# A change to a kernel

A Trainium2 kernel in Tile for eight cores. Each change is traced through the code before it is run; then its result is given, and at the end why.

## The inputs

From the reference program:

~~~python
D_MODEL = 2048
BATCH = 1
SEQ = 512
DEPTH = 1
CHUNK = 64
D_MIX = D_MODEL
SB_HEADS = 8
SB_HEAD_DIM = 128
SB_WIDTH = SB_HEADS * SB_HEAD_DIM
SB_BLOCK = 128
SG_GROUPS = 8
SG_WIDTH = D_MIX - SB_WIDTH
SG_GROUP_DIM = SG_WIDTH // SG_GROUPS
SG_BLOCK = 128
IN_WIDTH = 3 * SB_WIDTH + 2 * SG_WIDTH
PEER_HEADS = 8
PEER_N_KEYS = 128
PEER_N_EXPERTS = PEER_N_KEYS * PEER_N_KEYS
PEER_KEY_DIM = 128
PEER_TOPK = 16
PEER_TOKEN_BLOCK = 128
RMS_EPS = 1e-6
kernel_name = 'hybrid_stickbreak_gmlp_peer'
_drawn_inputs = setup_float32
def setup_float32(seed: int = 0) -> dict:
    key = jax.random.key(0)
    ks = jax.random.split(key, 16)
    f32 = jnp.float32
    nrm = lambda k, shape, scale: jax.random.normal(k, shape, f32) * scale
    gain = lambda k, shape: 1.0 + 0.02 * jax.random.normal(k, shape, f32)
    return {
        'x': jax.random.normal(ks[0], (BATCH, SEQ, D_MODEL), f32),
        'norm_mix': gain(ks[1], (DEPTH, D_MODEL)),
        'w_in': nrm(ks[2], (DEPTH, D_MODEL, IN_WIDTH), D_MODEL ** -0.5),
        'q_norm': gain(ks[3], (DEPTH, SB_HEAD_DIM)),
        'k_norm': gain(ks[4], (DEPTH, SB_HEAD_DIM)),
        'sg_norm': gain(ks[5], (DEPTH, SG_GROUPS, SG_GROUP_DIM)),
        'sg_w': nrm(ks[6], (DEPTH, SG_GROUPS, SG_BLOCK, SG_BLOCK), SG_BLOCK ** -0.5),
        'sg_b': 1.0 + 0.1 * jax.random.normal(ks[7], (DEPTH, SG_GROUPS, SG_BLOCK), f32),
        'out_norm_sb': gain(ks[8], (DEPTH, SB_WIDTH)),
        'out_norm_sg': gain(ks[9], (DEPTH, SG_WIDTH)),
        'w_out': nrm(ks[10], (DEPTH, D_MIX, D_MODEL), D_MIX ** -0.5),
        'norm_ffn': gain(ks[11], (DEPTH, D_MODEL)),
        'peer_w_query': nrm(ks[12], (DEPTH, D_MODEL, PEER_HEADS * 2 * PEER_KEY_DIM), D_MODEL ** -0.5),
        'peer_sub_keys': nrm(ks[13], (DEPTH, 2, PEER_N_KEYS, PEER_KEY_DIM), PEER_KEY_DIM ** -0.5),
        'peer_u': nrm(ks[14], (DEPTH, PEER_N_EXPERTS, D_MODEL), D_MODEL ** -0.5),
        'peer_v': nrm(ks[15], (DEPTH, PEER_N_EXPERTS, D_MODEL), PEER_HEADS ** -0.5),
    }
def setup_float32(seed=0):
    import zlib
    import numpy as np
    out = dict(_drawn_inputs(seed))
    spreads = {}
    factors = {'q_norm': 5.451,
     'k_norm': 5.368,
     'sg_norm': 4.2,
     'out_norm_sb': 3.449,
     'out_norm_sg': 3.451,
     'norm_ffn': 3.034}
    for name, (base, spread) in spreads.items():
        noise = np.random.default_rng([zlib.crc32(name.encode()), seed]).standard_normal(out[name].shape)
        drawn = base * np.exp(spread * noise) if base else spread * noise
        out[name] = __import__('jax').numpy.asarray(drawn.astype(out[name].dtype))
    for name, factor in factors.items():
        out[name] = (out[name] * factor).astype(out[name].dtype)
    return out
def setup_inputs():
    return {k: jnp.asarray(v).astype(jnp.bfloat16) for k, v in setup_float32(0).items()}
~~~

## The kernel

This version passes the check below. Parts that the changes do not touch are left out, as marked.

~~~python
from contextlib import ExitStack
import concourse.bass as bass
from concourse import mybir
from concourse.masks import make_identity
BF = mybir.dt.bfloat16
F32 = mybir.dt.float32
U32 = mybir.dt.uint32
AF = mybir.ActivationFunctionType
ALU = mybir.AluOpType
AX = mybir.AxisListType
GROUPS = [list(range(8))]
EPS = 1e-6
NEG = -3.0e38
KB = 1024
# ... lines 15 to 27 left out
def kernel(tc, ins, outs):
    nc = tc.nc
    out = outs[0]
    with ExitStack() as es:
        const = es.enter_context(tc.sbuf_pool(name="const", bufs=1))
        uvp = es.enter_context(tc.sbuf_pool(name="uvp", bufs=1))
        ph = es.enter_context(tc.sbuf_pool(name="ph", bufs=1))
        small = es.enter_context(tc.sbuf_pool(name="small", bufs=1))
        psb = es.enter_context(tc.psum_pool(name="psb", bufs=5))
        pst = es.enter_context(tc.psum_pool(name="pst", bufs=1))
        psu = es.enter_context(tc.psum_pool(name="psu", bufs=2))
        es.enter_context(tc.manual_schedule(engines={ET.PE, ET.DVE, ET.Activation}))
        def big(name):
            return psb.tile([128, 512], F32, name=name, tag="big")
        def tpb(name):
            return pst.tile([128, 1024], BF, name=name, tag="tp")
        def tpf(name):
            return pst.tile([128, 512], F32, name=name, tag="tp")
        def utp(name):
            return psu.tile([128, 1024], BF, name=name, tag="utp")
        def sm(shape, name, dt=F32):
            return small.tile(shape, dt, name=name, tag=name)
        pid = nc.sync.partition_id()
        xt = [ph.tile([128, 4, 512], BF, name=f"x{c}", offset=c * 4 * KB) for c in range(4)]
        prow = const.tile([16, 128], BF, name="prow")
        prowq = const.tile([2, 128], BF, name="prowq")
        prows = const.tile([3, 128], BF, name="prows")
# ... lines 55 to 57 left out
        for c in range(4):
            w_c = ph.tile([128, 4, 640], BF, name=f"win{c}", offset=40 * KB + c * 5 * KB)
            win.append(w_c)
        def load_w(c, s):
            src = wn[0, c * 512:(c + 1) * 512, bass.ds(pid * 128 + s * 1024, 128)]
            nc.sync.dma_start(out=win[c][:, :, s * 128:(s + 1) * 128], in_=src.rearrange("(k p) c -> p k c", p=128))
# ... lines 64 to 72 left out
        nc.sync.dma_start(out=prows[0:1, :], in_=ins["sg_norm"][0, :, :])
        nc.sync.dma_start(out=prows[1:2, :], in_=ins["out_norm_sb"][:, :])
        nc.sync.dma_start(out=prows[2:3, :], in_=ins["out_norm_sg"][:, :])
        nfrow = const.tile([1, 256], BF, name="nfrow")
        nc.sync.dma_start(out=nfrow[:].rearrange("o (a w) -> o a w", a=4),
                          in_=ins["norm_ffn"].rearrange("o (a w) -> o a w", a=4)[:, :, bass.ds(pid * 64, 64)])
        sgb = const.tile([1, 128], BF, name="sgb")
        nc.sync.dma_start(out=sgb[:], in_=ins["sg_b"][0, :, :])
        sgw = const.tile([128, 128], BF, name="sgw")
        nc.sync.dma_start(out=sgw[:], in_=ins["sg_w"][0, 0, :, :])
        skey = const.tile([128, 2, 128], BF, name="skey")
        nc.sync.dma_start(out=skey[:], in_=ins["peer_sub_keys"][0].rearrange("s n k -> n s k"))
        x_own = const.tile([128, 4, 256], BF, name="x_own")
# ... lines 86 to 88 left out
        zsel = const.tile([128, 15], F32, name="zsel")
        warm = const.tile([128, 512], BF, name="warm")
# ... lines 91 to 93 left out
        omask = const.tile([128, 8], F32, name="omask")
        nc.sync.dma_start(out=omask[:], in_=zsel[:, bass.ds(7 - pid, 8)])
        ident = const.tile([128, 128], BF, name="ident")
        make_identity(nc, ident[:])
        identf = const.tile([128, 128], F32, name="identf")
        make_identity(nc, identf[:])
        ones = const.tile([128, 128], BF, name="ones")
        nc.gpsimd.memset(ones[:], 1.0)
        onesf = const.tile([128, 128], F32, name="onesf")
        nc.gpsimd.memset(onesf[:], 1.0)
        negones = const.tile([128, 128], BF, name="negones")
        nc.gpsimd.memset(negones[:], -1.0)
        negtri = const.tile([128, 128], BF, name="negtri")
        nc.gpsimd.affine_select(out=negtri[:], in_=negones[:], pattern=[[-1, 128]], compare_op=ALU.is_ge,
                                fill=0.0, base=0, channel_multiplier=1)
        zeros = const.tile([128, 128], BF, name="zeros")
        nc.gpsimd.memset(zeros[:], 0.0)
        maskneg = const.tile([128, 128], BF, name="maskneg")
        nc.gpsimd.affine_select(out=maskneg[:], in_=zeros[:], pattern=[[1, 128]], compare_op=ALU.is_gt,
# ... lines 113 to 118 stand in the diff
        iota16 = const.tile([128, 16, 64], BF, name="iota16")
# ... lines 120 to 127 stand in the diff
            nc.vector.tensor_tensor(out=pay[:, o + n:o + 2 * n], in0=src, in1=pay[:, o:o + n], op=ALU.subtract)
        def sumhilo(dst, allv, o=512, n=4):
            v = allv[:, :, o:o + 2 * n].rearrange("p r (h t) -> p t h r", h=2)
            nc.vector.tensor_reduce(out=dst, in_=v, axis=AX.XY, op=ALU.add)
        wP = tpf("wP")
        for _ in range(7):
            nc.tensor.matmul(wP[:], warm[:, 0:128], warm[:], start=True, stop=True)
        gp = tpb("gp")
        nc.tensor.transpose(gp[:, 0:16], prow[0:16, :], ident[0:16, 0:16])
        gmix = const.tile([128, 16], F32, name="gmix")
        nc.vector.tensor_copy(gmix[:], gp[:, 0:16])
        ssx = sm([128, 16], "ssx")
        rsx = sm([128, 4], "rsx")
        junk = ph.tile([128, 512], BF, name="junk", offset=20 * KB)
        junk2 = ph.tile([128, 512], BF, name="junk2", offset=22 * KB)
        hT = ph.tile([128, 16, 512], BF, name="hT", offset=24 * KB)
        qP = big("qP")
        kP = big("kP")
        def xtr(c):
            for t in range(4):
                acc = ssx[:, c * 4 + t:c * 4 + t + 1]
                if t % 2 == 0:
                    nc.vector.scalar_tensor_tensor(out=junk2[:], in0=xt[c][:, t, :], scalar=1.0, in1=xt[c][:, t, :],
                                                   op0=ALU.mult, op1=ALU.mult, accum_out=acc)
                else:
                    nc.scalar.activation(junk[:], xt[c][:, t, :], AF.Square, accum_out=acc)
            for e in range(2):
                tp = utp(f"xT{c}{e}")
                for k in range(2):
                    for t in range(4):
                        nc.tensor.transpose(tp[:, k * 512 + t * 128:k * 512 + t * 128 + 128],
                                            xt[c][:, t, (e * 2 + k) * 128:(e * 2 + k + 1) * 128], ident[:])
                for k in range(2):
                    kt = c * 4 + e * 2 + k
                    if e == 0:
                        nc.vector.tensor_scalar(out=hT[:, kt, :], in0=tp[:, k * 512:(k + 1) * 512],
                                                scalar1=gmix[:, kt:kt + 1], scalar2=None, op0=ALU.mult)
                    else:
                        nc.scalar.activation(hT[:, kt, :], tp[:, k * 512:(k + 1) * 512], AF.Copy,
                                             scale=gmix[:, kt:kt + 1])
        def xmm(c, s_, p):
            for k in range(4):
                kt = c * 4 + k
                nc.tensor.matmul(p[:], win[c][:, k, s_ * 128:(s_ + 1) * 128], hT[:, kt, :], start=kt == 0, stop=kt == 15)
        xtr(0)
        for c in range(4):
            xmm(c, 0, qP)
            if c < 3:
# ... lines 176 to 182 stand in the diff
                dg = pool(f"{name}dg{t}")
                nc.vector.tensor_scalar(out=dg[:], in0=identf[:], scalar1=col[:, t:t + 1], scalar2=None, op0=ALU.mult)
                nc.tensor.matmul(p[:, t * 128:(t + 1) * 128], onesf[:], dg[:], start=True, stop=True)
            nc.vector.tensor_copy(dst, p[:, 0:n * 128])
        def uvt(name, slot):
            return uvp.tile([128, 2048], BF, name=name, offset=slot * 4 * KB)
        US = (0, 1, 2, 3, 4, 3, 4, 0, 1, 18, 19, 3, 4, 5, 6, 2)
        UT = (7, 8, 9, 10, 11, 12, 13, 14, 15, 16, 7, 8, 9, 10, 11, 12)
        VT = (17, 0, 1, 18, 13, 19, 3, 14, 4, 5, 6, 2, 15, 16, 7, 8)
# ... lines 192 to 195 left out
        def load_u(g, eng=nc.sync):
            us[g] = uvt(f"us{g}", US[g])
            src = ins["peer_u"][0, g * 128:(g + 1) * 128, :].rearrange("(m j) (a f) -> a j m f", m=4, a=4)
            dst = us[g][:].rearrange("p (m f) -> p m f", m=4)
            for a in range(4):
                eng.dma_start(out=dst[a * 32:(a + 1) * 32, :, :], in_=src[a])
        def utrans(*gs):
            for g in gs:
                ut[g] = uvt(f"ut{g}", UT[g])
                nc.vector.transpose(ut[g][:].bitcast(U32).rearrange("p (b m j) -> p b m j", b=8, m=4),
                                    us[g][:].bitcast(U32).rearrange("p (m b u) -> p b m u", m=4, b=8))
# ... lines 207 to 223 left out
        def keep_warm(n):
            for _ in range(n):
                wk_ = utp("wk")
                nc.tensor.matmul(wk_[:].bitcast(F32), warm[:, 0:128], warm[:], start=True, stop=True)
        def wcol(kt, s, n=1):
            return win[kt // 4][:, kt % 4, s * 128:(s + n) * 128]
        with tc.sbuf_pool(name="att", bufs=1) as att:
            def projT(s_, name, kts_=range(16), p=None):
                p = p or big(name)
                for kt in kts_:
                    nc.tensor.matmul(p[:], wcol(kt, s_), hT[:, kt, :], start=kt == 0, stop=kt == 15)
                return p
            def projt(s_, name, ts=(0, 1, 2, 3), p=None):
                p = p or big(name)
                for t in ts:
                    for kt in range(16):
# ... lines 240 to 291 stand in the diff
            zv = [z0[:, 0:512], z13[:, 0:384], z2[:, 0:256], z13[:, 384:512]]
            grp = [(z13, 512), (z0, 512), (z2, 256)]
            for j in (3, 1, 0, 2):
# ... lines 295 to 310 stand in the diff
            def nabs(i):
                z_, n = grp[i]
                ab[i] = ph.tile([128, n], F32, name=f"ab{i}", offset=i * 2 * KB)
                nc.scalar.activation(ab[i][:], z_[:, 0:n], AF.Abs)
                nc.scalar.activation(ab[i][:], ab[i][:], AF.Exp, scale=-1.0)
                nc.scalar.activation(ab[i][:], ab[i][:], AF.Ln, bias=1.0)
            def softp(i):
                z_, n = grp[i]
                f = ph.tile([128, n], F32, name=f"sp{i}", offset=6 * KB + i * 2 * KB)
                nc.vector.scalar_tensor_tensor(out=f[:], in0=z_[:, 0:n], scalar=0.0, in1=ab[i][:],
                                               op0=ALU.max, op1=ALU.add)
                sph[i] = att.tile([128, n], BF, name=f"sph{i}")
                spl[i] = att.tile([128, n], BF, name=f"spl{i}")
                nc.vector.tensor_copy(sph[i][:], f[:])
# ... lines 325 to 368 stand in the diff
            def mass(j):
                n = 512 - 128 * j
                z_ = zv[j]
                for jj in range(3, j, -1):
                    for p in range(2):
                        nc.tensor.matmul(z_[:, 128 * (jj - j):n], negones[:], hv[jj][p], start=False, stop=False,
# ... lines 375 to 404 stand in the diff
                ag = [(ysg_all, pay_sg), (ysb_all[0], sb[0][0]), (ysb_all[1], sb[1][0])]
                inc = [cc.remote_dma_broadcast_einops(d[:], p_[:], remote_sem=sem, repeat="R p f -> S p R f")
# ... lines 407 to 413 stand in the diff
            def ystat(rs, allv, n):
                sumhilo(rs, allv, n, n // 128)
                rstd_act(rs, rs, 1.0 / 1024)
            rs_sg = sm([128, 4], "rssg")
            rs_sb = sm([128, 4], "rssb")
            x1t = ph.tile([128, 4, 256], F32, name="x1t", offset=24 * KB)
            x1 = const.tile([128, 4, 256], BF, name="x1")
            ss2 = sm([128, 4], "ss2")
            xP = [None] * 4
# ... lines 423 to 426 left out
            def sg_mm(t):
                xP[t] = big(f"xP{t}")
# ... lines 429 to 431 left out
            def sg_el(t):
                nc.vector.scalar_tensor_tensor(out=x1t[:, t, :], in0=xP[t][:, 0:256], scalar=rs_sg[:, t:t + 1],
                                               in1=x_own[:, t, :], op0=ALU.mult, op1=ALU.add)
# ... lines 435 to 438 left out
            def x1_el(t):
                x1f[t] = ph.tile([128, 256], F32, name=f"x1f{t}", offset=28 * KB + t * KB)
                nc.vector.scalar_tensor_tensor(out=x1f[t][:], in0=xP[t][:, 256:512], scalar=rs_sb[:, t:t + 1],
                                               in1=x1t[:, t, :], op0=ALU.mult, op1=ALU.add)
                xg = ph.tile([128, 256], BF, name=f"xg{t}", offset=32 * KB + t * 512)
                nc.vector.tensor_tensor(out=xg[:], in0=x1f[t][:], in1=bB[:, 128:384], op=ALU.mult)
                xgs[t] = xg
                jk = ph.tile([128, 256], BF, name=f"jk{t}", offset=34 * KB + t * 512)
                nc.scalar.activation(jk[:], x1f[t][:], AF.Square, accum_out=ss2[:, t:t + 1])
            def x1_tr(t):
                h2p[t] = utp(f"h2p{t}")
                for j in range(2):
                    nc.tensor.transpose(h2p[t][:, j * 128:(j + 1) * 128],
                                        xgs[t][:].rearrange("p (c j) -> p j c", j=2)[:, j, :], ident[:])
            def x1_pay(t):
                pay = ph.tile([128, 258], BF, name=f"h2pay{t}", offset=36 * KB + t * KB)
                hilo(pay, ss2[:, t:t + 1], 256, 1)
                nc.vector.tensor_copy(pay[:, 0:256], h2p[t][:, 0:256])
                h2pay[t] = pay
# ... lines 458 to 480 left out
            x1_tr(2)
            x1_pay(2)
            x1_tr(3)
            x1_pay(3)
            for t in range(4):
                nc.scalar.copy(x1[:, t, :], x1f[t][:])
            h2 = [ph.tile([128, 8, 258], BF, name=f"h2{t}", offset=t * 4128) for t in range(4)]
            with tc.collective(replica_groups=GROUPS, shared_outs=[h[:] for h in h2], sems=4) as cc:
                inc = [cc.remote_dma_broadcast_einops(h2[t][:], h2pay[t][:], remote_sem=cc.sems[t],
# ... lines 490 to 496 stand in the diff
        kts = [(r, j) for r in range(8) for j in range(2)]
        h2s = ph.tile([128, 16, 512], BF, name="h2s", offset=60 * KB)
        with tc.sbuf_pool(name="gb", bufs=1) as gb:
            qa = [big("qa0"), big("qa1")]
            rs2 = sm([128, 4], "rs2")
            def h2stat(t):
                sumhilo(rs2[:, t:t + 1], h2[t], 256, 1)
                rstd_act(rs2[:, t:t + 1], rs2[:, t:t + 1], 1.0 / 2048)
            def qmm(t, m):
                for i, (r, j) in enumerate(kts):
                    nc.tensor.matmul(qa[m][:, t * 128:(t + 1) * 128], wq[r // 4][:, r % 4, j * 256 + m * 128:j * 256 + (m + 1) * 128],
                                     h2[t][:, r, j * 128:(j + 1) * 128], start=i == 0, stop=i == 15)
            rb = [None] * 4
            def rb_dg(t):
                dg = gb.tile([128, 128], BF, name=f"rbdg{t}")
                nc.vector.tensor_scalar(out=dg[:], in0=ident[:], scalar1=rs2[:, t:t + 1], scalar2=None, op0=ALU.mult)
                rb[t] = dg
            def rb_mm(t):
                p = tpf(f"rb{t}P")
                nc.tensor.matmul(p[:, 0:128], ones[:], rb[t][:], start=True, stop=True)
                rb[t] = gb.tile([128, 128], BF, name=f"rb{t}")
                nc.vector.tensor_copy(rb[t][:], p[:, 0:128])
            def h2scale(t, eng, r0, r1):
                eng.tensor_tensor(out=h2s[:, 2 * r0:2 * r1, t * 128:(t + 1) * 128].rearrange("p (r j) t -> p r j t", j=2),
                                  in0=h2[t][:, r0:r1, 0:256].rearrange("p r (j t) -> p r j t", j=2),
                                  in1=rb[t][:].unsqueeze(1).unsqueeze(1).to_broadcast([128, r1 - r0, 2, 128]), op=ALU.mult)
            qhi = [ph.tile([128, 512], BF, name=f"qhi{m}", offset=56 * KB + m * KB) for m in range(2)]
            qlo = [ph.tile([128, 512], BF, name=f"qlo{m}", offset=58 * KB + m * KB) for m in range(2)]
            qsq = [ph.tile([128, 512], BF, name=f"qsq{m}", offset=21 * KB + m * KB) for m in range(2)]
# ... lines 526 to 541 stand in the diff
            act = ph.tile([128, 16, 512], BF, name="act", offset=24 * KB)
            def ustage(g, hooks=(), fin=True):
                ap_ = big(f"a{g}")
                for i in range(16):
                    for at, fn in hooks:
                        if at == i:
                            fn()
                    nc.tensor.matmul(ap_[:], utv(g, i), h2s[:, i, :], start=i == 0, stop=i == 15)
                if not fin:
                    return ap_
                nc.scalar.activation(act[:, g, :], ap_[:], AF.Gelu)
            sP = [big("s1P"), big("s2P")]
            def score(m):
                for t in range(4):
                    for i, q_ in enumerate((qhi[m], qlo[m])):
                        nc.tensor.matmul(sP[m][:, t * 128:(t + 1) * 128], q_[:, t * 128:(t + 1) * 128], skT[:, m, :],
                                         start=i == 0, stop=i == 1)
            ssqP = tpf("ssqP")
            ssq = sm([128, 4], "ssq")
            def score1():
                score(1)
                for t in range(4):
                    for m in range(2):
                        nc.tensor.matmul(ssqP[:, t:t + 1], qsq[m][:, t * 128:(t + 1) * 128], ones[:, 0:1],
# ... lines 566 to 572 stand in the diff
                ustage(g)
            sc = sm([128, 4], "sc")
            tv = gb.tile([128, 2, 4, 16], F32, name="tv")
            ti = gb.tile([128, 2, 4, 16], U32, name="ti")
            for m in range(2):
                if m == 1:
                    nc.vector.tensor_tensor(out=sc[:], in0=rs2[:], in1=rs2[:], op=ALU.mult)
                    nc.vector.tensor_tensor(out=sc[:], in0=sc[:], in1=ssq[:, 0:4], op=ALU.mult)
                for t in range(4):
                    s_in = sP[m][:, t * 128:(t + 1) * 128]
                    wk = gb.tile([128, 128], F32, name="wk", bufs=2)
# ... lines 584 to 590 left out
            cand = ph.tile([128, 4, 16, 16], F32, name="cand", offset=16896)
            nc.vector.tensor_tensor(out=cand[:], in0=tv[:, 0, :, :].unsqueeze(3).to_broadcast([128, 4, 16, 16]),
                                    in1=tv[:, 1, :, :].unsqueeze(2).to_broadcast([128, 4, 16, 16]), op=ALU.add)
            cv = gb.tile([128, 4, 16], F32, name="cv")
            ci = gb.tile([128, 4, 16], U32, name="ci")
            for t in range(4):
                c_in = cand[:, t, :, :].rearrange("p a b -> p (a b)")
                wk2 = gb.tile([128, 256], F32, name="wk2", bufs=2)
# ... lines 599 to 603 left out
            rstd_act(sc[:], sc[:], 1.0 / 256)
# ... lines 605 to 607 left out
            nc.vector.tensor_tensor(out=sc[:], in0=sc[:], in1=rs2[:], op=ALU.mult)
            nc.vector.tensor_tensor(out=gd[:], in0=cv[:], in1=cv[:, :, 0:1].to_broadcast([128, 4, 16]), op=ALU.subtract)
            nc.vector.tensor_tensor(out=gd[:], in0=gd[:], in1=sc[:].unsqueeze(2).to_broadcast([128, 4, 16]), op=ALU.mult)
            ustage(5, ((4, lambda: nc.scalar.activation(gd[:], gd[:], AF.Exp)),))
            utrans(7, 8)
            gz = sm([128, 4], "gz")
            nc.vector.tensor_reduce(out=gz[:], in_=gd[:], axis=AX.X, op=ALU.add)
            nc.vector.reciprocal(gz[:], gz[:])
            nc.vector.tensor_tensor(out=trip[:, 2, :].rearrange("p (t k) -> p t k", t=4), in0=gd[:],
                                    in1=gz[:].unsqueeze(2).to_broadcast([128, 4, 16]), op=ALU.mult)
# ... lines 618 to 623 left out
            for m in range(2):
                eq = gb.tile([128, 16, 64], BF, name="eq")
                nc.vector.tensor_tensor(out=eq[:], in0=iota16[:],
                                        in1=abb[:, m, :].unsqueeze(1).to_broadcast([128, 16, 64]), op=ALU.is_equal)
                eqv = eq[:].rearrange("p a (t k) -> p t k a", t=4)
                pr_ = ph.tile([128, 4, 16, 16], BF, name=f"pr{m}", offset=56 * KB + m * 2 * KB)
                nc.vector.tensor_tensor(out=pr_[:], in0=eqv,
                                        in1=tib[:, m, :].rearrange("p (t a) -> p t a", t=4).unsqueeze(2).to_broadcast([128, 4, 16, 16]),
                                        op=ALU.mult)
                with nc.allow_low_precision("integers below 128 are exact in bf16"):
                    nc.vector.tensor_reduce(out=trip[:, m, :].rearrange("p (t k) -> p t k", t=4), in_=pr_[:],
                                            axis=AX.X, op=ALU.add)
            ustage(6)
            src = gb.tile([16, 8, 3, 64], BF, name="src")
            def trs():
                for q0, qn_ in ((0, 2), (2, 1)):
                    tr = tpb(f"tr{q0}") if q0 == 0 else utp(f"tr{q0}")
                    for q in range(q0, q0 + qn_):
                        for t in range(4):
                            o = (q - q0) * 512 + t * 128
                            nc.tensor.transpose(tr[0:16, o:o + 128], trip[:, q, t * 16:(t + 1) * 16], ident[:])
                    for q in range(q0, q0 + qn_):
                        nc.vector.tensor_copy(src[:, :, q, :],
                                              tr[0:16, (q - q0) * 512:(q - q0 + 1) * 512].rearrange("p (s t) -> p s t", s=8))
            ustage(7, ((4, trs),))
            utrans(9, 10, 11)
            ustage(8)
            rec = gb.tile([128, 3, 64], BF, name="rec")
            with tc.collective(replica_groups=GROUPS, shared_outs=[rec[:]], sems=1) as cc:
                inc = cc.remote_dma_broadcast_einops(rec[:].rearrange("p q t -> p (q t)"),
                                                     src[:].rearrange("p s q t -> p s (q t)"),
                                                     remote_sem=cc.sems[0], rearrange="R k S t -> S (R k) t")
                cc.wait_inc(cc.sems[0], inc, acquire=[rec[:]])
            gs = ph.tile([128, 128, 64], BF, name="gs", offset=40 * KB)
            for c in range(4):
                oh2 = gb.tile([128, 128, 16], BF, name="oh2", bufs=2)
                oh1 = gb.tile([128, 128, 16], BF, name="oh1", bufs=2)
                tsl = slice(c * 16, (c + 1) * 16)
                nc.vector.tensor_tensor(out=oh2[:], in0=iota[:],
                                        in1=rec[:, 1, tsl].unsqueeze(1).to_broadcast([128, 128, 16]), op=ALU.is_equal)
                nc.vector.tensor_tensor(out=oh1[:], in0=iota[:],
                                        in1=rec[:, 0, tsl].unsqueeze(1).to_broadcast([128, 128, 16]), op=ALU.is_equal)
                nc.vector.tensor_tensor(out=oh1[:], in0=oh1[:],
                                        in1=rec[:, 2, tsl].unsqueeze(1).to_broadcast([128, 128, 16]), op=ALU.mult)
                def gchunk(b, c=c, oh1=oh1, oh2=oh2):
                    gp4 = psu.tile([128, 512], F32, name=f"gp{c}{b}", tag="utp")
# ... lines 670 to 673 left out
                    dst = gs[:, :, t0:t0 + 4].rearrange("p i t -> p t i")
                    srcv = gp4[:].rearrange("p (t i) -> p t i", t=4)
                    nc.scalar.copy(dst, srcv)
                utrans(*((12,), (13,), (14, 15), ())[c])
                ustage(9 + c, [(4 * b, lambda b=b: gchunk(b)) for b in range(4)])
            grec = ph.tile([128, 8, 16, 64], BF, name="grec", offset=0)
# ... lines 680 to 692 left out
            for g in range(16):
                nc.vector.tensor_tensor(out=act[:, g, :].rearrange("p (r t) -> p r t", r=8),
                                        in0=act[:, g, :].rearrange("p (r t) -> p r t", r=8),
                                        in1=grec[:, :, g, :], op=ALU.mult)
            def comm(a2a=(), gather=()):
# ... lines 698 to 704 left out
                for (part, t, c0, c1, base, rcv), oc, orow in gather:
                    nc.sync.dma_start(out=out[0, t * 128:(t + 1) * 128, c0:c1], in_=orow[:].rearrange("p s f -> p (s f)"))
            def reduce(pc):
                part, t, c0, c1, base, rcv = pc
                w = (c1 - c0) // 8
                oc = ph.tile([128, w], BF, name=f"oc{t}{c0}", offset=56 * KB + t * 512 + c0 // 4)
                with nc.allow_low_precision("summed in fp32, rounded once"):
                    nc.vector.tensor_reduce(out=oc[:], in_=rcv[:].rearrange("p r f -> p f r"), axis=AX.X, op=ALU.add)
                return pc, oc, ph.tile([128, 8, w], BF, name=f"orow{t}{c0}", offset=40 * KB + base)
            def piece(t, c0, c1, hook=None):
                w = (c1 - c0) // 8
                base = (t % 2) * 4 * KB + c0 * 2
                part = ph.tile([128, 8, w], BF, name=f"part{t}{c0}", offset=base)
                row = part[:].rearrange("p s f -> p (s f)")
                for a in range(c0, c1, 512):
                    n = min(512, c1 - a)
                    op = big(f"o{t}{a}")
# ... lines 722 to 725 left out
                    xr = gb.tile([128, 8, 64], BF, name="xr", bufs=2)
                    nc.vector.tensor_tensor(out=xr[:, 0:nr, :], op=ALU.mult,
                                            in0=x1[:, t, a // 512 * 64:a // 512 * 64 + 64].unsqueeze(1).to_broadcast([128, nr, 64]),
                                            in1=omask[:, r0:r0 + nr].unsqueeze(2).to_broadcast([128, nr, 64]))
                    nc.vector.tensor_tensor(out=row[:, a - c0:a - c0 + n], in0=op[:, 0:n],
                                            in1=xr[:, 0:nr, :].rearrange("p r w -> p (r w)"), op=ALU.add)
                    if hook and a == c0:
                        hook()
                rcv = ph.tile([128, 8, w], BF, name=f"rcv{t}{c0}", offset=8 * KB + base)
                return (part, t, c0, c1, base, rcv)
# ... lines 736 to 748 left out
~~~

## The check

Each version is built for the chip and then run in the instruction-level simulator with its race detector on. The run must end, and the outputs must be finite and agree with the reference within bounds. A version can fail by a data race, a semaphore race, a deadlock, NaN or inf, wrong values, a read of memory that it has not written, or a refusal by the build. The simulator fills memory that was never written with NaN and refuses most reads of bytes that still belong to an earlier tile. Tile gives a tile its slot at its first write; tiles of one tag take their slots in the order in which the code first writes them, while other ready work may be reordered; a deadlock over slots is found when the kernel is built.

## Change 1, to the kernel above

~~~diff
--- before.py
+++ after.py
@@ -113,6 +113,8 @@
                                 fill=-30000.0, base=0, channel_multiplier=-1)
         eps = const.tile([128, 1], F32, name="eps")
         nc.gpsimd.memset(eps[:], EPS)
+        eps2 = const.tile([128, 1], F32, name="eps2")
+        nc.gpsimd.memset(eps2[:], EPS * EPS)
         iota = const.tile([128, 128, 16], BF, name="iota")
         nc.gpsimd.iota(iota[:], pattern=[[1, 128], [0, 16]], base=0, channel_multiplier=0,
                        allow_small_or_imprecise_dtypes=True)
@@ -120,8 +122,8 @@
         nc.gpsimd.iota(iota16[:], pattern=[[1, 16], [0, 64]], base=0, channel_multiplier=0,
                        allow_small_or_imprecise_dtypes=True)
         nc.scalar.preload_act_table_set("natural_log_exp_and_others")
-        def rstd_act(dst, src, scale):
-            nc.scalar.activation(dst, src, AF.Ln, scale=scale, bias=eps[:, 0:1])
+        def rstd_act(dst, src, scale, bias=eps):
+            nc.scalar.activation(dst, src, AF.Ln, scale=scale, bias=bias[:, 0:1])
             nc.scalar.activation(dst, dst, AF.Exp, scale=-0.5)
         def hilo(pay, src, o=512, n=4):
             nc.vector.tensor_copy(pay[:, o:o + n], src)
@@ -176,7 +178,12 @@
                 xtr(c + 1)
             xmm(c, 1, kP)
         nc.vector.tensor_reduce(out=rsx[:], in_=ssx[:].rearrange("p (c t) -> p t c", c=4), axis=AX.X, op=ALU.add)
-        rstd_act(rsx[:], rsx[:], 1.0 / 2048)
+        dge = ph.tile([128, 4, 128], BF, name="dge", offset=12 * KB)
+        nc.vector.scalar_tensor_tensor(out=dge[:], in0=ident[:].unsqueeze(1).to_broadcast([128, 4, 128]),
+                                       scalar=EPS * 128 / 2048, in1=rsx[:].unsqueeze(2).to_broadcast([128, 4, 128]),
+                                       op0=ALU.mult, op1=ALU.mult)
+        rsr = sm([128, 4], "rsr")
+        rstd_act(rsr[:], rsx[:], 1.0 / 2048)
         def bcast_rows(dst, col, n, pool, name):
             p = tpf(name + "P")
             for t in range(n):
@@ -240,52 +247,32 @@
                         nc.tensor.matmul(p[:, t * 128:(t + 1) * 128], hT[:, kt, t * 128:(t + 1) * 128], wcol(kt, s_),
                                          start=kt == 0, stop=kt == 15)
                 return p
-            rbx = ph.tile([128, 512], F32, name="rbx", offset=17 * KB)
-            bcast_rows(rbx[:], rsx, 4, lambda nm: att.tile([128, 128], F32, name=nm, tag="dgx", bufs=4), "rbx")
+            qsq = att.tile([128, 512], BF, name="qsq")
+            ksq = att.tile([128, 512], BF, name="ksq")
+            nc.scalar.activation(qsq[:], qP[:], AF.Square)
+            nc.scalar.activation(ksq[:], kP[:], AF.Square)
             gpq = utp("gpq")
             nc.tensor.transpose(gpq[:, 0:2], prowq[0:2, :], ident[0:2, 0:2])
-            gP = projt(4, "gP", (0, 1))
-            qx = ph.tile([128, 512], F32, name="qx", offset=12 * KB)
-            kx = ph.tile([128, 512], F32, name="kx", offset=14 * KB)
-            qsq = att.tile([128, 512], BF, name="qsq")
-            ksq = att.tile([128, 512], BF, name="ksq")
-            nc.vector.tensor_tensor(out=qx[:], in0=qP[:], in1=rbx[:], op=ALU.mult)
-            nc.scalar.activation(qsq[:], qx[:], AF.Square)
-            nc.vector.tensor_tensor(out=kx[:], in0=kP[:], in1=rbx[:], op=ALU.mult)
-            nc.scalar.activation(ksq[:], kx[:], AF.Square)
             gqk = const.tile([128, 2], F32, name="gqk")
             nc.vector.tensor_copy(gqk[:], gpq[:, 0:2])
             nc.vector.tensor_scalar(out=gqk[:, 0:1], in0=gqk[:, 0:1], scalar1=128.0 ** -0.5, scalar2=None, op0=ALU.mult)
             qms = tpf("qms")
-            nc.tensor.matmul(qms[:], ones[:], qsq[:], start=True, stop=True)
-            projt(4, "gP", (2,), gP)
             kms = psu.tile([128, 512], F32, name="kms", tag="utp")
-            nc.tensor.matmul(kms[:], ones[:], ksq[:], start=True, stop=True)
-            projt(4, "gP", (3,), gP)
-            def qk2(qx_, ms, gain, name):
+            for p_, sq_ in ((qms, qsq), (kms, ksq)):
+                nc.tensor.matmul(p_[:], ones[:], dge[:].rearrange("p t c -> p (t c)"), start=True, stop=False)
+                nc.tensor.matmul(p_[:], ones[:], sq_[:], start=False, stop=True)
+            gP = projt(4, "gP", (0,))
+            def qk2(qP_, ms, gain, name):
                 rs = att.tile([128, 512], F32, name="qkrs", bufs=2)
-                rstd_act(rs[:], ms[:], 1.0 / 128)
+                rstd_act(rs[:], ms[:], 1.0 / 128, eps2)
                 dst = att.tile([128, 512], F32, name=name + "n")
-                nc.vector.scalar_tensor_tensor(out=dst[:], in0=qx_[:], scalar=gain, in1=rs[:],
+                nc.vector.scalar_tensor_tensor(out=dst[:], in0=qP_[:], scalar=gain, in1=rs[:],
                                                op0=ALU.mult, op1=ALU.mult)
                 return dst
-            qn = qk2(qx, qms, gqk[:, 0:1], "q")
-            kn = qk2(kx, kms, gqk[:, 1:2], "k")
-            vg = att.tile([128, 512], F32, name="vg")
-            for t in range(4):
-                nc.scalar.activation(vg[:, t * 128:(t + 1) * 128], gP[:, t * 128:(t + 1) * 128], AF.Gelu,
-                                     scale=rsx[:, t:t + 1])
-            nc.scalar.preload_act_table_set("natural_log_exp_and_others")
-            ssv = sm([128, 4], "ssv")
-            vsq = ph.tile([128, 512], F32, name="vsq", offset=22 * KB)
-            nc.vector.tensor_tensor(out=vsq[:], in0=vg[:], in1=vg[:], op=ALU.mult)
-            nc.vector.tensor_reduce(out=ssv[:], in_=vsq[:].rearrange("p (t c) -> p t c", t=4), axis=AX.X, op=ALU.add)
-            rsv = sm([128, 4], "rsv")
-            rstd_act(rsv[:], ssv[:], 1.0 / 128)
-            vb = att.tile([128, 4, 128], BF, name="vb")
-            nc.vector.tensor_tensor(out=vb[:], in0=vg[:].rearrange("p (t c) -> p t c", t=4),
-                                    in1=rsv[:].unsqueeze(2).to_broadcast([128, 4, 128]), op=ALU.mult)
-            uP = projT(3, "uP", range(6))
+            qn = qk2(qP, qms, gqk[:, 0:1], "q")
+            kn = qk2(kP, kms, gqk[:, 1:2], "k")
+            rbx = ph.tile([128, 512], F32, name="rbx", offset=17 * KB)
+            bcast_rows(rbx[:], rsr, 4, lambda nm: att.tile([128, 128], F32, name=nm, tag="dgx", bufs=4), "rbx")
             z0 = big("z0")
             z13 = big("z13")
             z2 = psu.tile([128, 512], F32, name="z2", tag="utp")
@@ -295,16 +282,8 @@
                 nc.tensor.matmul(zv[j], kn[:, j * 128:(j + 1) * 128], qn[:, j * 128:512], start=j != 1, stop=True,
                                  skip_group_check=j == 1)
                 nc.tensor.matmul(zv[j][:, 0:128], ident[:], maskneg[:], start=False, stop=True, skip_group_check=True)
-            projT(3, "uP", range(6, 16), uP)
-            gp2 = tpb("gp2")
-            nc.tensor.transpose(gp2[:, 0:3], prows[0:3, :], ident[0:3, 0:3])
-            nc.tensor.transpose(gp2[:, 128:256], sgw[:], ident[:])
-            nc.tensor.transpose(gp2[:, 256:384], skey[:, 0, :], ident[:])
-            nc.tensor.transpose(gp2[:, 384:512], skey[:, 1, :], ident[:])
-            bBp = psu.tile([128, 512], F32, name="bBp", tag="utp")
-            nc.tensor.matmul(bBp[:, 0:128], ones[0:1, :], sgb[0:1, :], start=True, stop=True)
-            nc.tensor.matmul(bBp[:, 128:384], ones[0:1, :], nfrow[0:1, :], start=True, stop=True)
-            vP = projt(2, "vP", (0, 1))
+            projt(4, "gP", (1, 2, 3), gP)
+            uP = projT(3, "uP")
             sph = [None] * 3
             spl = [None] * 3
             ab = [None] * 3
@@ -325,44 +304,53 @@
                 nc.vector.tensor_tensor(out=spl[i][:], in0=f[:], in1=sph[i][:], op=ALU.subtract)
             for i in range(3):
                 nabs(i)
-            softp(0)
+            for i in range(3):
+                softp(i)
             us_ = ph.tile([128, 512], F32, name="us_", offset=20 * KB)
             nc.vector.tensor_tensor(out=us_[:], in0=uP[:], in1=rbx[:], op=ALU.mult)
             uT = att.tile([128, 512], BF, name="uT")
+            vg = att.tile([128, 512], F32, name="vg")
+            for t in range(4):
+                nc.scalar.activation(vg[:, t * 128:(t + 1) * 128], gP[:, t * 128:(t + 1) * 128], AF.Gelu,
+                                     scale=rsr[:, t:t + 1])
             nc.scalar.activation(uT[:], us_[:], AF.Gelu)
             nc.scalar.preload_act_table_set("natural_log_exp_and_others")
+            ssv = sm([128, 4], "ssv")
+            vsq = ph.tile([128, 512], F32, name="vsq", offset=22 * KB)
+            nc.vector.tensor_tensor(out=vsq[:], in0=vg[:], in1=vg[:], op=ALU.mult)
+            nc.vector.tensor_reduce(out=ssv[:], in_=vsq[:].rearrange("p (t c) -> p t c", t=4), axis=AX.X, op=ALU.add)
+            rsv = sm([128, 4], "rsv")
+            rstd_act(rsv[:], ssv[:], 1.0 / 128)
+            vb = att.tile([128, 4, 128], BF, name="vb")
+            nc.vector.tensor_tensor(out=vb[:], in0=vg[:].rearrange("p (t c) -> p t c", t=4),
+                                    in1=rsv[:].unsqueeze(2).to_broadcast([128, 4, 128]), op=ALU.mult)
+            vP = projt(2, "vP", (0,))
+            gp2 = tpb("gp2")
+            nc.tensor.transpose(gp2[:, 0:3], prows[0:3, :], ident[0:3, 0:3])
+            nc.tensor.transpose(gp2[:, 128:256], sgw[:], ident[:])
+            nc.tensor.transpose(gp2[:, 256:384], skey[:, 0, :], ident[:])
+            nc.tensor.transpose(gp2[:, 384:512], skey[:, 1, :], ident[:])
+            bBp = psu.tile([128, 512], F32, name="bBp", tag="utp")
+            nc.tensor.matmul(bBp[:, 0:128], ones[0:1, :], sgb[0:1, :], start=True, stop=True)
+            nc.tensor.matmul(bBp[:, 128:384], ones[0:1, :], nfrow[0:1, :], start=True, stop=True)
             gains = const.tile([128, 3], F32, name="gains")
             nc.vector.tensor_copy(gains[:], gp2[:, 0:3])
             sgwT = const.tile([128, 128], BF, name="sgwT")
             nc.vector.tensor_copy(sgwT[:], gp2[:, 128:256])
             nc.vector.memset(sgwT[64:128, 0:64], 0.0)
             skT = const.tile([128, 2, 128], BF, name="skT")
-            nc.scalar.copy(skT[:].rearrange("p s n -> p (s n)"), gp2[:, 256:512])
             bB = const.tile([128, 384], F32, name="bB")
-            nc.scalar.copy(bB[:], bBp[:, 0:384])
-            mP = big("mP")
-            for t in range(4):
-                nc.tensor.matmul(mP[:, t * 128:(t + 1) * 128], vb[:, t, :], sgwT[:], start=True, stop=True)
-            softp(1)
-            softp(2)
-            ysg = att.tile([128, 512], F32, name="ysg")
-            nc.vector.scalar_tensor_tensor(out=ysg[:].rearrange("p (t c) -> p t c", t=4),
-                                           in0=mP[:].rearrange("p (t c) -> p t c", t=4), scalar=gains[:, 0:1],
-                                           in1=bB[:, 0:128].unsqueeze(1).to_broadcast([128, 4, 128]),
-                                           op0=ALU.mult, op1=ALU.add)
-            nc.vector.tensor_tensor(out=ysg[:], in0=ysg[:], in1=uT[:], op=ALU.mult)
             def pay_y(src, gain, name, n=512):
                 pay = att.tile([128, n + n // 64], BF, name=name + "pay")
                 sq = att.tile([128, n], BF, name=name + "ysq")
                 nc.scalar.activation(sq[:], src, AF.Square)
                 nc.vector.tensor_scalar(out=pay[:, 0:n], in0=src, scalar1=gain, scalar2=None, op0=ALU.mult)
                 return pay, sq
-            def pay_ss(pay, sq, name, n=512):
+            def ss_mm(sq, name, n=512):
                 sp = tpf(name + "ss")
                 for t in range(n // 128):
                     nc.tensor.matmul(sp[:, t:t + 1], sq[:, t * 128:(t + 1) * 128], ones[:, 0:1], start=True, stop=True)
-                hilo(pay, sp[:, 0:n // 128], n, n // 128)
-            projt(2, "vP", (2, 3), vP)
+                return sp[:, 0:n // 128]
             hv = [[sph[1][:, 0:512], spl[1][:, 0:512]], [sph[0][:, 0:384], spl[0][:, 0:384]],
                   [sph[2][:, 0:256], spl[2][:, 0:256]], [sph[0][:, 384:512], spl[0][:, 384:512]]]
             wj = [None] * 4
@@ -375,30 +363,52 @@
                                          skip_group_check=True)
                 for p in range(2):
                     nc.tensor.matmul(z_[:, 0:n], negtri[:], hv[j][p], start=False, stop=p == 1, skip_group_check=True)
+            def weight(j):
+                n = 512 - 128 * j
                 wj[j] = att.tile([128, n], BF, name=f"w{j}")
-                nc.scalar.activation(wj[j][:], z_[:, 0:n], AF.Exp)
+                nc.scalar.activation(wj[j][:], zv[j][:, 0:n], AF.Exp)
+            vv = att.tile([128, 512], BF, name="vv")
+            def vv_t(t):
+                nc.scalar.activation(vv[:, t * 128:(t + 1) * 128], vP[:, t * 128:(t + 1) * 128], AF.Copy,
+                                     scale=rsr[:, t:t + 1])
+            nc.scalar.copy(bB[:], bBp[:, 0:384])
             mass(3)
             mass(2)
+            projt(2, "vP", (1,), vP)
+            mass(1)
+            mass(0)
+            for j in (3, 2, 1, 0):
+                weight(j)
+            vv_t(0)
+            vv_t(1)
+            projt(2, "vP", (2,), vP)
+            mP = big("mP")
+            for t in range(4):
+                nc.tensor.matmul(mP[:, t * 128:(t + 1) * 128], vb[:, t, :], sgwT[:], start=True, stop=True)
+            ysg = att.tile([128, 512], F32, name="ysg")
+            nc.vector.scalar_tensor_tensor(out=ysg[:].rearrange("p (t c) -> p t c", t=4),
+                                           in0=mP[:].rearrange("p (t c) -> p t c", t=4), scalar=gains[:, 0:1],
+                                           in1=bB[:, 0:128].unsqueeze(1).to_broadcast([128, 4, 128]),
+                                           op0=ALU.mult, op1=ALU.add)
+            nc.vector.tensor_tensor(out=ysg[:], in0=ysg[:], in1=uT[:], op=ALU.mult)
             pay_sg, sq_sg = pay_y(ysg[:], gains[:, 2:3], "sg")
-            vv = att.tile([128, 512], BF, name="vv")
-            for t in range(4):
-                nc.scalar.activation(vv[:, t * 128:(t + 1) * 128], vP[:, t * 128:(t + 1) * 128], AF.Copy,
-                                     scale=rsx[:, t:t + 1])
-            mass(1)
-            pay_ss(pay_sg, sq_sg, "sg")
-            mass(0)
-            utrans(0, 1)
-            yP = big("yP")
-            for j in range(2):
-                nc.tensor.matmul(yP[:, j * 128:256], vv[:, j * 128:(j + 1) * 128], wj[j][:, 0:256 - j * 128],
-                                 start=j == 0, stop=j == 1)
-            for j in range(4):
-                c0 = max(256, j * 128)
-                nc.tensor.matmul(yP[:, c0:512], vv[:, j * 128:(j + 1) * 128], wj[j][:, c0 - j * 128:512 - j * 128],
-                                 start=j == 0, stop=j == 3)
-            sb = [pay_y(yP[:, h * 256:(h + 1) * 256], gains[:, 1:2], f"sb{h}", 256) for h in range(2)]
+            vv_t(2)
+            projt(2, "vP", (3,), vP)
+            vv_t(3)
+            hilo(pay_sg, ss_mm(sq_sg, "sg"))
+            utrans(0)
+            yP = [big(f"yP{h}") for h in range(2)]
             for h in range(2):
-                pay_ss(*sb[h], f"sb{h}", 256)
+                nj = 2 * h + 2
+                for j in range(nj):
+                    c0 = max(h * 256, j * 128)
+                    nc.tensor.matmul(yP[h][:, c0 - h * 256:256], vv[:, j * 128:(j + 1) * 128],
+                                     wj[j][:, c0 - j * 128:h * 256 + 256 - j * 128], start=j == 0, stop=j == nj - 1)
+            sb = [pay_y(yP[h][:, 0:256], gains[:, 1:2], f"sb{h}", 256) for h in range(2)]
+            keep_warm(1)
+            for h in range(2):
+                hilo(sb[h][0], ss_mm(sb[h][1], f"sb{h}", 256), 256, 2)
+            nc.scalar.copy(skT[:].rearrange("p s n -> p (s n)"), gp2[:, 256:512])
             ysg_all = ph.tile([128, 8, 520], BF, name="sgall", offset=60 * KB)
             ysb_all = [ph.tile([128, 8, 260], BF, name=f"sball{h}", offset=69 * KB + h * 4160) for h in range(2)]
             with tc.collective(replica_groups=GROUPS, shared_outs=[y_[:] for y_ in (ysg_all, *ysb_all)], sems=3) as cc:
@@ -407,7 +417,7 @@
                        for (d, p_), sem in zip(ag, cc.sems)]
                 for (d, _), sem, i in zip(ag, cc.sems, inc):
                     cc.wait_inc(sem, i, acquire=[d[:]])
-            utrans(2)
+            utrans(1, 2)
             load_wq(0)
             load_wq(1)
             keep_warm(1)
@@ -490,7 +500,7 @@
                                                       repeat="R p f -> S p R f") for t in range(4)]
                 for t in range(4):
                     cc.wait_inc(cc.sems[t], inc[t], acquire=[h2[t][:]])
-            utrans(3, 4)
+            utrans(3)
             for g in range(5, 15):
                 load_u(g)
             keep_warm(1)
@@ -526,16 +536,20 @@
             def qsplit(m):
                 nc.scalar.copy(qhi[m][:], qa[m][:])
                 nc.vector.tensor_tensor(out=qlo[m][:], in0=qa[m][:], in1=qhi[m][:], op=ALU.subtract)
+            def rb_scale(t):
+                rb_mm(t)
+                h2scale(t, nc.gpsimd, 6, 8)
+                h2scale(t, nc.vector, 0, 6)
             for t in range(4):
-                qmm(t, 0)
                 h2stat(t)
                 rb_dg(t)
+                qmm(t, 0)
+                if t > 0:
+                    rb_scale(t - 1)
                 if t == 3:
                     qsplit(0)
+                    rb_scale(3)
                 qmm(t, 1)
-                rb_mm(t)
-                h2scale(t, nc.gpsimd, 7, 8)
-                h2scale(t, nc.vector, 0, 7)
             qsplit(1)
             for m in range(2):
                 nc.scalar.activation(qsq[m][:], qa[m][:], AF.Square)
@@ -566,7 +580,7 @@
                                          start=m == 0, stop=m == 1)
                 nc.scalar.copy(ssq[:], ssqP[:, 0:4])
             a0 = ustage(0, ((3, lambda: score(0)), (8, score1)), False)
-            utrans(5, 6)
+            utrans(4, 5, 6)
             load_u(15)
             nc.scalar.activation(act[:, 0, :], a0[:], AF.Gelu)
             for g in range(1, 4):
~~~

### Trace

1. Hunks in order.
   - `eps2` const [128,1], and `rstd_act` gains a `bias` argument.
   - New `dge` in `ph` at 12 KB, [128,4,128] BF, 1 KB. `rsr` now takes the rstd, and `rsx` keeps the raw sum.
   - Q/K normalisation uses raw `qP`/`kP`. An epsilon matmul goes into `qms` (tag "tp") and `kms` (tag "utp"). `rbx` comes later.
   - `gP`, `uP`, `gp2`, `bBp`, `vg`, `vb` and `vP` move. The exps split off into `weight(j)`.
   - `pay_ss` becomes `ss_mm` plus `hilo`. `yP` becomes two "big" tiles. The `skT` copy moves to after the `sb` statistics.
   - `utrans(1)` and `utrans(4)` move later. The query loop is reordered through `rb_scale`.

2. Does the new algebra hold? `dge[p,t,c]` = ident[p,c] · rsx[p,t] · EPS·128/2048. Ones contracted with it puts 128·EPS·ssx/2048 at column t*128+c, for token t*128+c. Then `rstd_act(rs[:], ms[:], 1.0 / 128, eps2)` takes mean(q²) + EPS·ssx/2048 + EPS². The old value was q·r over sqrt(mean(q²)r² + EPS), with 1/r² = ssx/2048 + EPS. Multiplying through by 1/r² gives the same expression. `eps2` is 1e-12, which fp32 holds. The values agree.

3. Are the renamed operands all written before use? `rsr` is written by `rstd_act(rsr[:], rsx[:], 1.0 / 2048)`, and `rbx`, `vg` and `vv_t` read `rsr`. `dge` reads `rsx` after its reduce, and nothing overwrites it. `dge` covers 12 to 13 KB, over `x3` (12 to 16 KB), whose printed readers are in `xtr(3)`, earlier in the code. `sp2` ends at 11 KB and `rbx` starts at 17 KB, so neither meets `dge`.

4. Are the PSUM accumulations legal? In `qms`, matmul one has start=True over 512 columns, and matmul two has start=False over the same columns. `kms` is another bank, so its clear does not touch `qms`. The PSUM page of the Trainium skill says that `first_mm` clears bits over the bank, not data. `projt` for later `t` therefore leaves finished columns of `gP` and `vP` readable. In `yP[1]`, j=0 covers columns 0:256 with start=True. j=1 and j=2 add 256 columns (c0=256), and j=3 adds 128:256 with `wj[3][:, 0:128]`. `yP[0]` takes j=0 over 0:256 and j=1 over 128:256 with `wj[1][:, 0:128]`. These are sound.

5. Do the five "big" slots suffice? First writes run `qP, kP, gP, z13, z0, uP, vP, mP, yP0, yP1`.
   - Five have had their first write by `z0`.
   - `uP` needs `qP` or `kP`, both last read in `qk2`, issued earlier. `vP` takes the other.
   - `mP` needs one more. `gP` was last read by the `vg` Gelus and `uP` by `us_`, both issued earlier.
   - `yP0` and `yP1` come after all `weight` exps, which free `z13` and `z0`, and the other of `gP`/`uP` is free too.

   Every needed release stands before its taker.

6. The two "utp" slots: `gpq, kms, z2, bBp, wk`. `z2` needs `gpq`, released by the `gqk` copy. `bBp` needs `kms`, released by the Ln in `qk2`. `wk` from `keep_warm(1)` needs `z2` (last read in `weight(2)`) or `bBp` (read by the `bB` copy). Both are earlier.

7. The single "tp" slot: `pst = es.enter_context(tc.psum_pool(name="pst", bufs=1))`. First writes run `qms`, `rbxP`, `gp2`, `sgss`, `sb0ss`, `sb1ss`.
   - `rbxP` after `qms`: the Ln on `qms` stands before `bcast_rows`.
   - `gp2` after `rbxP`: `nc.vector.tensor_copy(dst, p[:, 0:n * 128])` stands before it.
   - `sgss` after `gp2`: who reads `gp2` last? `gains` and `sgwT` read it at once, on DVE. The third reader is `nc.scalar.copy(skT[:].rearrange("p s n -> p (s n)"), gp2[:, 256:512])`, which now stands after the loop `hilo(sb[h][0], ss_mm(sb[h][1], f"sb{h}", 256), 256, 2)`.

   So `gp2` is still owed a read when `ss_mm(sq_sg, "sg")` makes its first write to `sgss`.

8. Can that read run before `sgss`? The code says `tc.manual_schedule(engines={ET.PE, ET.DVE, ET.Activation})`, which by its name fixes the written order on those three engines.
   - PE order: matmuls into `sgss`, then `yP` matmuls, `wk`, then `sb0ss`.
   - Activation order: `sq_sg` Square, `vv_t(2)`, `vv_t(3)`, the two Squares of `pay_y(yP[h][:, 0:256], ...)`, then the `skT` copy.

   The first `sgss` matmul waits for the release of `gp2`. That release waits for the `skT` copy. The copy stands behind the Squares of `yP[0]` and `yP[1]`. Those need the `yP` matmuls, which stand behind the `sgss` matmul on PE. The cycle is closed.

9. Could a second slot or another pool break it? `ss_mm` uses `tpf`, which is `pst.tile(..., tag="tp")`, the same tag as `tpb("gp2")`, and `bufs=1`. PSUM is full: 5 + 1 + 2 one-bank slots make the eight banks the PSUM page gives. In the removed text the `skT` copy followed `gp2` directly, so the release preceded `pay_ss`. Only an Activation order other than the written one would free the copy, and the manual schedule excludes that.

10. The remaining places. Does `utrans(4)` after the loads matter? `US[4]` and `US[6]` are both slot 4, and `for g in range(5, 15): load_u(g)` precedes `utrans(4, 5, 6)`. The load of `us6` must therefore wait for a DVE transpose written later, after `ustage(0)`. `ustage(0)` needs `h2s` and `ut0`, neither of them from these loads, so by the printed lines the DMA queue is delayed rather than locked. How the pool treats two tiles at one fixed offset in that order is not shown. If it were a fault, it would lie in the same waiting class or later in the program. `utrans(1, 2)` writes slots 8 and 9. Which loads stand before it is left out.

11. The query loop: `rb_scale(t - 1)` follows `rb_dg(t - 1)`, so `rb[t-1]` is the diagonal before `rb_mm` replaces it. `rb{t}P` tiles in "tp" are each copied before the next. `qsplit(0)` follows `qmm(3, 0)`. The GpSimd part takes r 6 to 8 and the DVE part 0 to 6, which together are all eight. GpSimd touches only SBUF operands. This closes.

12. Weighing: the algebra, the "big" and "utp" slots and the query loop hold. The circular wait over the one "tp" slot between `gp2`, `sgss`, `yP` and the `skT` copy is present on every schedule that keeps the written order on PE and Activation. The build's slot check meets it before any simulated value. The late `utrans(4)` is a lesser doubt. The forecast is a deadlock, found when the kernel is built.

Verdict before the run: it deadlocks (chance of passing: 4 in 100).

### Result

The version deadlocked.

~~~text
concourse.bass_interp.DeadlockException: Deadlock detected!
Tile sgss_720 (needed by I-721, InstMatmult from kernel.py::352) is waiting for a slot of tag 'tp' of pool 'pst' (bufs=1); all of that tag's slots are held by gp2_611.
Tile wq0_774 (needed by I-775, InstDMACopy from kernel.py::230) is waiting for a slot of tag 'offset=8192 bytes=4096 bufs=1 align_bytes=32' of pool 'uvp' (bufs=1); all of that tag's slots are held by us2_394.
Tile us5_944 (needed by I-945, InstDMACopy from kernel.py::208) is waiting for a slot of tag 'offset=12288 bytes=4096 bufs=1 align_bytes=32' of pool 'uvp' (bufs=1); all of that tag's slots are held by us3_399.
Tile us6_949 (needed by I-950, InstDMACopy from kernel.py::208) is waiting for a slot of tag 'offset=16384 bytes=4096 bufs=1 align_bytes=32' of pool 'uvp' (bufs=1); all of that tag's slots are held by us4_404.
Tile us7_954 (needed by I-955, InstDMACopy from kernel.py::208) is waiting for a slot of tag 'offset=0 bytes=4096 bufs=1 align_bytes=32' of pool 'uvp' (bufs=1); all of that tag's slots are held by us0_374.
Tile us8_959 (needed by I-960, InstDMACopy from kernel.py::208) is waiting for a slot of tag 'offset=4096 bytes=4096 bufs=1 align_bytes=32' of pool 'uvp' (bufs=1); all of that tag's slots are held by us1_379.
Tile us13_984 (needed by I-985, InstDMACopy from kernel.py::208) is waiting for a slot of tag 'offset=20480 bytes=4096 bufs=1 align_bytes=32' of pool 'uvp' (bufs=1); all of that tag's slots are held by wo1_384.
Tile us14_989 (needed by I-990, InstDMACopy from kernel.py::208) is waiting for a slot of tag 'offset=24576 bytes=4096 bufs=1 align_bytes=32' of pool 'uvp' (bufs=1); all of that tag's slots are held by wo0_389.
Tile vt0_1790 (needed by I-1791, InstDMACopy from kernel.py::705) is waiting for a slot of tag 'offset=69632 bytes=4096 bufs=1 align_bytes=32' of pool 'uvp' (bufs=1); all of that tag's slots are held by wq1_779.
[cut]
~~~

## Trying a fix

Steps 7 and 8 found it: `sgss_720` waits for the only `tp` slot (`bufs=1`), held by `gp2_611` until the late `skT` copy. A repair must place that copy before the Squares of `yP`; beside the `bB` copy keeps the new matmul order. The printed list is cut.

~~~diff
--- before.py
+++ after.py
@@ -373,4 +373,5 @@
                                      scale=rsr[:, t:t + 1])
             nc.scalar.copy(bB[:], bBp[:, 0:384])
+            nc.scalar.copy(skT[:].rearrange("p s n -> p (s n)"), gp2[:, 256:512])
             mass(3)
             mass(2)
@@ -409,5 +410,4 @@
             for h in range(2):
                 hilo(sb[h][0], ss_mm(sb[h][1], f"sb{h}", 256), 256, 2)
-            nc.scalar.copy(skT[:].rearrange("p s n -> p (s n)"), gp2[:, 256:512])
             ysg_all = ph.tile([128, 8, 520], BF, name="sgall", offset=60 * KB)
             ysb_all = [ph.tile([128, 8, 260], BF, name=f"sball{h}", offset=69 * KB + h * 4160) for h in range(2)]
~~~

The copy now waits for nothing that stands behind the `sgss` matmul, so `gp2` is released before `sgss`. No tile or byte is added. The late `utrans(4)` should be harmless: the passing kernel already loaded `us11` and `us12` into the slots of `us5` and `us6` before `utrans(5, 6)`. A fault in left-out lines, or a race hidden by the deadlock, remains possible but is less likely. Chance of passing: 88 in 100.

The patched version passed the check.

The run confirms the patch: the deadlock is gone and nothing behind it fails; the patched version was not run on a chip. It cures the fault.

"must" is too strong: the `sgss` matmuls and their `hilo` could instead stand after the `yP` matmuls. Given up is the late place of the `skT` copy, now ahead of the `weight` exps.

## Why change 1 failed

The rule that decides the case comes from the code and the message: with one slot, the old tile's last read must not stand behind work that needs the new tile. `tc.manual_schedule` holds each of the three engines to its written order, so no other order can free the read.

Before the change the `skT` copy stood ahead of `pay_ss` and of the Squares of `yP`, and that order protected these lines.

On a chip. The build stops while the instructions are being ordered, so no program exists and nothing reaches a chip.

The trace in hindsight. The forecast before the change ran was right. Steps 7 and 8 decided it.

Two side remarks in step 9 are false. It says that in the removed text the copy "followed `gp2` directly". Between them stood, among other lines, `projt(2, "vP", (0, 1))`, the three `nabs`, `softp(0)`, the `uT` Gelu and the `gains` and `sgwT` copies. It did precede `pay_ss`, which is what the step needed. The step also says that "Only" another Activation order would free the copy. A PE order with the `yP` matmuls before the `sgss` matmuls would free it too, but the written order excludes that as well.

Step 8 took the fixed order from the name `manual_schedule`; the deadlock agrees. Step 10's doubt over `us6` and `us4` is settled: the patched version has the same loads before `utrans(4, 5, 6)` and passed, so that order alone does not lock. Step 10 left the loads before `utrans(1, 2)` open, as those lines are left out; the patched version keeps that call and passed.

To carry over. When a read of a tile is moved later under a fixed engine order, find the first write that must take over the tile's slot; in a `bufs=1` tag it is the tag's next first write. Check that neither the moved read nor anything ahead of it on its own engine is that write, or depends on that write or on work queued behind it.
